# A change to a kernel

A Trainium2 kernel in raw Bass. Each change is traced through the code before it is run; then its result is given, and at the end why.

## The inputs

From the reference program:

~~~python
D_MODEL = 1024
BATCH = 1
SEQ = 1024
DEPTH = 1
DEC_BATCH = 8
DEC_SEQ = 1
PAST_LEN = 8192
PAGE_SIZE = 128
D_MIX = D_MODEL
D_HGRN = D_MIX // 2
D_S5 = D_MIX - D_HGRN
HGRN_HEAD_DIM = 128
HGRN_HEADS = D_HGRN // HGRN_HEAD_DIM
HGRN_CHUNK = 64
S5_GROUP_CH = 16
S5_GROUPS = D_S5 // S5_GROUP_CH
S5_STATE = 64
D_FF = ((8 * D_MODEL // 3 + 127) // 128) * 128
CONV_W = 3
D_IN_PROJ = 4 * D_HGRN + D_S5
ALPHA = (2 * DEPTH) ** 0.25
BETA = (8 * DEPTH) ** -0.25
LN_EPS = 1e-5
RMS_EPS = 1e-6
F_FLOOR = 1e-20
kernel_name = "hymba_hgrn2_s5_convffn_deepnorm_step"
~~~

The reference program's inputs, by name, type and shape:

~~~text
x_prompt: float32 [1, 1024, 1024]
x_sample: float32 [8, 1, 1024]
state_hgrn: float32 [1, 8, 4, 128, 128]
state_s5_re: float32 [1, 8, 32, 64]
state_s5_im: float32 [1, 8, 32, 64]
cache_ffn_conv: float32 [1, 8, 2, 5632]
w_in: float32 [1, 1024, 2560]
hgrn_lb_logits: float32 [1, 512]
hgrn_norm_g: float32 [1, 128]
s5_lambda_re: float32 [1, 32, 64]
s5_lambda_im: float32 [1, 32, 64]
s5_log_dt: float32 [1, 32]
s5_b_re: float32 [1, 32, 64, 16]
s5_b_im: float32 [1, 32, 64, 16]
s5_c_re: float32 [1, 32, 16, 64]
s5_c_im: float32 [1, 32, 16, 64]
s5_d: float32 [1, 512]
w_glu: float32 [1, 512, 512]
w_out: float32 [1, 1024, 1024]
ln1_g: float32 [1, 1024]
ln1_b: float32 [1, 1024]
w_ffn_up: float32 [1, 1024, 5632]
ffn_conv_w: float32 [1, 3, 5632]
ffn_conv_b: float32 [1, 5632]
w_ffn_down: float32 [1, 2816, 1024]
ln2_g: float32 [1, 1024]
ln2_b: float32 [1, 1024]
~~~

## The kernel

This version passes the check below. Parts that the changes do not touch are left out, as marked.

~~~python
import concourse.bass as bass
from concourse import mybir
from contextlib import ExitStack
F32 = mybir.dt.float32
F32R = mybir.dt.float32r
ALU = mybir.AluOpType
ACT = mybir.ActivationFunctionType
P = 128
D = 1024
KD = D // P
TP = 1024
NS = 8
T = TP + NS
NB = 3
CW = T // NB
# ... lines 16 to 18 left out
FF = 2816
JT = FF // P
G = 32
GC = G // HEADS
PR = GC // 2
SS = 64
L = 8
NL = TP // L
UC = NS + NL + NS
HC = NS + 1 + NL
ALPHA = 2.0 ** 0.25
# ... lines 30 to 37 stand in the diff
INV_TWO_PI = 0.15915494309189535
ROUND = 12582912.0
PI_SAFE = 3.1415925
U_N, F_N, GLU_N, OUT_N, FFN_N = 0, 4, 16, 20, 22
# ... lines 42 to 44 left out
HELD = 2 * NB
ACT_LEVEL = 6
LAST_BANKS = [3 * m + b for m, b in LAST[:HELD]]
# ... lines 48 to 53 left out
DIRECT = (14, 15)
# ... lines 55 to 83 left out
        last = len(rows_of(n)) - 1
# ... lines 85 to 108 left out
        elif step in ("a+", "b+"):
# ... lines 110 to 114 left out
        elif step in ("kt", "kv", "o"):
            o.append((step, h - 1))
        elif step in ("f0", "f1", "f2"):
# ... lines 118 to 153 left out
        elif step in ("zh", "zl"):
# ... lines 155 to 179 left out
        for step, slot in zip(S5_STEPS, S5_SLOTS[c]):
# ... lines 181 to 235 left out
        elif s[0] in parts:
# ... lines 237 to 241 left out
    return i % 6 if i else 6 + AHEAD_BANK
# ... lines 243 to 256 stand in the diff
        out += [("up", j0), ("down", q)] + [("up", j) for j in range(j0 + 1, j0 + nk)]
    return out + [("last", len(PARTS) - 1)]
STAGES = stages()
def weights_of(stage):
    kind, j = stage
    if kind == "up":
        return [("tile", j, s) for s in range(2)] if j < PLAIN else [("combo", j, x) for x in PREPARED]
    return [(kind, j, m) for m in range(KD)]
JOBS = [w for st in STAGES[1:] for w in weights_of(st)]
HI_COUNT = {w: i + 1 for i, w in enumerate(JOBS)}
LO_COUNT = {w: i + 1 for kinds in (("combo",), ("tile", "down", "last")) for i, w in enumerate(w for w in JOBS if w[0] in kinds)}
SUM_COUNT = {("combo", j, x): len(SUMS) * (j - PLAIN) + i + 1 for j in range(PLAIN, JT) for i, x in enumerate(SUMS)}
def group_count(j, name):
    return len(GROUPS) * (j - PLAIN) + [g for g, _ in GROUPS].index(name) + 1
def piece_count(j, name):
    return len(PIECES) * (j - PLAIN) + PIECES.index(name) + 1
def mix_count(j, name):
    return len(MIXES) * (j - PLAIN) + MIXES.index(name) + 1
def part_of(j):
    return max(q for q, (j0, _) in enumerate(PARTS) if j0 <= j)
# ... lines 277 to 286 left out
LOAD = load_numbers()
def slots_of(w):
    kind, j, x = w
    if kind == "combo":
        return [COMBOS.index(x)]
    if kind == "tile":
        return [4 * j + 2 * x, 4 * j + 2 * x + 1]
    return [2 * (x % 4), 2 * (x % 4) + 1]
def slot_users():
    before, user = {}, {}
# ... lines 297 to 305 left out
class Lane:
    def __init__(self, eng, own):
        self.eng, self.own, self.count, self.last = eng, own, {}, None
    def __call__(self, ins, event=None, by=1):
# ... lines 310 to 313 left out
        sem = self.own if event is None else event
        ins.then_inc(sem, by)
        key = id(sem)
        self.count[key] = self.count.get(key, 0) + by
        self.last = (sem, self.count[key])
# ... lines 319 to 323 left out
def layer(nc, xT, w_units, w_v, w_glu, w_out, w_up, w_dn, s5q, s5p, dskip, lbl, normg, lnp, convp, s0, cache_old,
          yT, hp, s5st, cache_new, hs, cache_row0):
    ctx = ExitStack()
    with ctx:
        def sb(name, shape, dt=F32, c=ctx):
            return c.enter_context(nc.sbuf_tensor(name, shape, dt))
        def sem(name):
            return ctx.enter_context(nc.semaphore(name))
        XH, XL = sb("XH", [P, KD, T], F32R), sb("XL", [P, KD, T], F32R)
        raw = [sb(f"raw{i}", [P, KD * P]) for i in range(2)]
        wh = [sb(f"wh{i}", [P, KD * P], F32R) for i in range(2)]
        p0 = ExitStack()
        WS = [sb(f"WS{i}", [P, KD * P], F32, p0) for i in range(2)]
# ... lines 337 to 344 left out
        psum = ctx.enter_context(nc.psum_tensor("psum", [P, 8, 512], F32))
# ... lines 346 to 357 left out
        E = sb("E", [P, 2, PR, NL], F32, pa)
# ... lines 359 to 380 left out
        FZ, Q, SG, K, QP, DP, SC = ([even[x], odd[x]] for x in ("FZ", "Q", "SG", "K", "QP", "DP", "SC"))
# ... lines 382 to 394 left out
        TR = sb("TR", [P, KD, T], F32R, p2)
        p2.close()
        R = sb("R", [P, KD, T])
# ... lines 398 to 401 left out
        WOL = [sb(f"WOL{m}", [P, KD * P], F32R, p2) for m in range(2, KD)]
# ... lines 403 to 409 stand in the diff
        p2.close()
# ... lines 411 to 417 stand in the diff
        yscr = nc.dram_tensor("yscr", [HEADS, P, GC * (NS + NL)], F32).ap()
# ... lines 419 to 421 left out
        def sems(names):
            return (sem(x) for x in names.split())
        def two(name):
            return [sem(f"{name}{i}") for i in range(2)]
# ... lines 426 to 450 left out
        acc1, mean1, xc1, sq1, sq1_low, sq_high = sems("acc1 mean1 xc1 sq1 sq1_low sq_high")
# ... lines 452 to 455 left out
        cp_in, cache_out = two("cp_in"), two("cache_out")
        halo, u_full, h0_ready, conv_done, silu_done = sems("halo u_full h0_ready conv_done silu_done")
        a_ready, a_hi, a_lo, row0_out = sems("a_ready a_hi a_lo row0_out")
# ... lines 459 to 465 stand in the diff
        block = ctx.enter_context(nc.Block())
        def banks(slot):
            return psum[:, 3 * slot:3 * slot + 3, 0:CW]
# ... lines 469 to 485 left out
        def blk(b):
            return slice(CW * b, CW * b + CW)
# ... lines 488 to 493 left out
        def half(buf, slot):
            return buf[slot // 2][:, HW * (slot % 2):HW * (slot % 2) + HW]
        def raw_half(x):
            i = int(x[2]) - 1
            return raw[int(x[1]) - 1][:, HW * i:HW * i + HW]
        def in_raw(n):
            return loaded[n % 2], 16 * (n // 2 + 1)
        def used(w):
            kind, j, x = w
            if kind == "combo":
                return group_done, group_count(j, [g for g, c in GROUPS if c == x][-1])
            if kind == "tile":
# ... lines 506 to 533 stand in the diff
            if n < OUT_N:
# ... lines 535 to 539 left out
        def _(sp):
# ... lines 541 to 548 left out
            def store_unit(n):
                sp.wait_ge(*evacuated(n))
                dst = uscr[n] if n < F_N else fscr[n - F_N]
# ... lines 552 to 682 left out
            def weights_in(w):
# ... lines 684 to 686 left out
                if kind == "up":
                    src, width = w_up[2 * j + x], KD * P
                else:
                    j0, nk = PARTS[j]
                    src, width = w_dn[x, :, j0 * P:(j0 + nk) * P], nk * P
# ... lines 692 to 696 left out
            def store_cache(j):
                for s in range(2):
                    sp.wait_ge(*full(j, s))
                    sp.dma_start(cache_new[2 * j + s], ub[s][:, TP:2 + T]).then_inc(cache_out[s], 16)
            def residual_in(q, m):
                if q == 0:
# ... lines 703 to 717 stand in the diff
                sp.dma_start(rscr[m], staged(m)).then_inc(rs_out[STAGE[m]], 16)
# ... lines 719 to 724 left out
            for b0, b1 in ((0, 2), (2, NB)):
                sp.wait_ge(x1_hi, KD * b1)
                for m in range(KD):
                    sp.dma_start(rscr[m][:, CW * b0:CW * b1], R[:, m, CW * b0:CW * b1]).then_inc(r_saved[b0 // 2], 16)
            for (kind, j), before, nxt in zip(STAGES[1:], STAGES, STAGES[2:] + [None]):
                if kind == "up":
                    weights_in((nxt[0], nxt[1], 0))
                    conv_params(j, 0)
                    if before[0] == "up":
                        store_cache(j - 1)
                    weights_in((nxt[0], nxt[1], 1))
# ... lines 736 to 766 stand in the diff
                    for m in range(KD):
                        sp.wait_ge(*stored_down(j - 1, m))
                    sp.wait_ge(group_done, group_count(JT - 1, GROUPS[-1][0]))
                    for m in range(KD):
                        if m >= 4:
                            weights_in(("last", j, m))
                        sp.dma_start(R[:, m, :], rscr[m]).then_inc(row_in[m], 16)
# ... lines 774 to 786 left out
        def _(act):
# ... lines 788 to 965 left out
            def hi(w):
                kind, j, x = w
                for u in BEFORE[w]:
                    if u == ("tile", 0, 0) or u == ("tile", 0, 1):
                        act.wait_ge(mm_done, FFN_N + u[2] + 1)
                    else:
                        act.wait_ge(*used(u))
                if kind == "combo" and x[0] == "A":
                    act.wait_ge(*in_raw(LOAD["up", j, int(x[1]) - 1]))
                    dst, src = half(wh, COMBOS.index(x)), raw_half(x)
                elif kind == "combo":
                    act.wait_ge(w_sum, SUM_COUNT[w])
                    i = COMBOS.index(x)
                    dst, src = half(wh, i), half(WS, i)
                elif kind == "tile":
                    act.wait_ge(*in_raw(LOAD["up", j, x]))
                    dst, src = wh[2 * j + x][:, :], raw[x][:, :]
                else:
                    act.wait_ge(*in_raw(LOAD[w]))
                    n = PARTS[j][1] * P
                    dst, src = wh[x % 4][:, 0:n], raw[x % 2][:, 0:n]
                act.activation(dst, src, ACT.Copy).then_inc(w_hi, 1)
# ... lines 988 to 1015 left out
            def evacuate_tile(j, s):
# ... lines 1017 to 1026 left out
                act.activation(b3(ub[s][:, 2:2 + T]), banks(s), ACT.Copy).then_inc(u_full, 1)
                act.activation(b3(hb[s][:, :]), banks(s), ACT.Identity, scale=cp[s][:, 2:3], bias=cp[s][:, 3:4]).then_inc(h_full[s], 1)
# ... lines 1029 to 1040 stand in the diff
                act.activation(hb[1][:, :], hb[1][:, :], ACT.Silu).then_inc(silu_done, 1)
            def gated_hi(j):
                q = part_of(j)
# ... lines 1044 to 1054 stand in the diff
                evacuate_tile(0, s)
            for (kind, j), before, nxt in zip(STAGES[1:], STAGES, STAGES[2:] + [None]):
# ... lines 1057 to 1114 stand in the diff
                        act.wait_ge(*stored_down(before[1], 7))
                    tap(j, 1)
                elif kind == "down":
                    silu(before[1])
                    for m in range(4, KD):
                        hi(("down", j, m))
                    for w in todo:
# ... lines 1122 to 1127 stand in the diff
                            gated_hi(JT - 1)
                        act.wait_ge(*in_raw(LOAD["last", j, m]))
                        n = PARTS[j][1] * P
                        act.activation(XH[:, m, 0:n], raw[m % 2][:, 0:n], ACT.Copy).then_inc(w_hi, 1)
            exp_and_ln()
            for s in range(2):
                act.wait_ge(cache_out[s], 16 * JT)
# ... lines 1135 to 1261 left out
        def _(pe):
# ... lines 1263 to 1508 left out
            def three(bank, w, k, xh, xl, start, stop, go_on=False):
                w_h, w_l = w
                for p_, (a, x) in enumerate(((w_h, xh), (w_h, xl), (w_l, xh))):
                    ins = nc.tensor.matmul(psum[:, bank, 0:CW], a[:, k * P:(k + 1) * P], x, start=(start and p_ == 0), stop=(stop and p_ == 2),
                                           skip_group_check=go_on)
                return ins
            def plain_pair(j):
                for s in range(2):
                    pe.wait_ge(*low_done(("tile", j, s)))
                    pe.wait_ge(h_full[s], j)
                    w = wh[2 * j + s], wl[2 * j + s]
                    for k in range(KD):
                        for b in range(NB):
# ... lines 1522 to 1577 stand in the diff
                for m in range(KD):
# ... lines 1579 to 1588 stand in the diff
                        for b in range(NB):
                            last = three(3 * (m % 2) + b, (wh[m % 4], wl[m % 4]), k, AH[:, k, blk(b)], AL[:, k, blk(b)], k == 0, k == nk - 1)
# ... lines 1591 to 1599 left out
            def group(i, ks):
                m, b = LAST[i]
                bank = LAST_BANKS[i % HELD]
# ... lines 1603 to 1610 stand in the diff
            def mean(b):
# ... lines 1612 to 1616 left out
                nc.tensor.matmul(psum[:, 6, 0:CW], ones_ln[:, :], R[:, KD - 1, blk(b)], start=False, stop=True).then_inc(mean2, 1)
            def variance(b):
# ... lines 1619 to 1623 left out
                nc.tensor.matmul(psum[:, 7, 0:CW], ones_ln[:, :], sqacc[:, 1, :], start=False, stop=True).then_inc(var2, 1)
            for i in range(HELD):
                m, b = LAST[i]
# ... lines 1627 to 1641 stand in the diff
                    pe.wait_ge(*low_done(("last", q, m)))
                pe.wait_ge(last_evac, i - HELD + 1)
# ... lines 1644 to 1660 left out
        def _(dve):
# ... lines 1662 to 2027 left out
            def scale_x1(b):
                def low(m):
                    dve.wait_ge(x1_hi, KD * b + m + 1)
                    me(TT(XL[:, m, blk(b)], R[:, m, blk(b)], XH[:, m, blk(b)].bitcast(F32), ALU.subtract), x1_lo)
# ... lines 2032 to 2058 left out
            scale_x1(NB - 1)
            me(dve.memset(ub[0][:, 0:2], 0.0))
# ... lines 2061 to 2079 stand in the diff
                for u in BEFORE["combo", j, x]:
                    if u == ("tile", 0, 0) or u == ("tile", 0, 1):
                        dve.wait_ge(mm_done, FFN_N + u[2] + 1)
                    else:
                        dve.wait_ge(*used(u))
                dst = half(WS, slot)
                s2, s3 = half(WS, COMBOS.index("S2")), half(WS, COMBOS.index("S3"))
                if x == "S3":
                    for s in range(2):
                        dve.wait_ge(*in_raw(LOAD["up", j, s]))
                    a, b_, op = raw_half("A11"), raw_half("A21"), ALU.subtract
                elif x == "S2":
                    dve.wait_ge(w_sum, SUM_COUNT["combo", j, "S3"])
                    a, b_, op = raw_half("A22"), s3, ALU.subtract
                elif x == "S1":
                    a, b_, op = raw_half("A21"), raw_half("A22"), ALU.add
                else:
                    dve.wait_ge(w_sum, SUM_COUNT["combo", j, "S2"])
                    a, b_, op = raw_half("A12"), s2, ALU.subtract
                TT(dst, a, b_, op).then_inc(w_sum, 1)
            def low_up(j, x):
                dve.wait_ge(w_hi, HI_COUNT["combo", j, x])
                i = COMBOS.index(x)
                src = raw_half(x) if x[0] == "A" else half(WS, i)
                TT(half(wl, i), src, half(wh, i).bitcast(F32), ALU.subtract).then_inc(c_lo, 1)
# ... lines 2105 to 2111 stand in the diff
                dve.wait_ge(cp_in[s], 16 * (j + 1))
                h_, u_, w = hb[s], ub[s], cp[s]
                STT(h_[:, 0:TP], u_[:, 1:1 + TP], w[:, 1:2], h_[:, 0:TP], ALU.mult, ALU.add)
                STT(h_[:, TP:T], w[:, 12:20], w[:, 1:2], h_[:, TP:T], ALU.mult, ALU.add).then_inc(h0_ready, 1)
                dve.wait_ge(h0_ready, 2 * j + s + 1)
                STT(h_[:, 0:TP], u_[:, 0:TP], w[:, 0:1], h_[:, 0:TP], ALU.mult, ALU.add)
# ... lines 2118 to 2188 stand in the diff
                    for m in range(KD):
                        dve.wait_ge(down_done, KD * j + m + 1)
                        dve.wait_ge(stage_in[STAGE[m]], 16 * (staged_before(j, m) + 2))
# ... lines 2192 to 2195 left out
                            TT(r, r, banks(m % 2), ALU.add).then_inc(down_evac, 1)
                        if m == 0:
# ... lines 2198 to 2213 stand in the diff
            def center(b):
# ... lines 2215 to 2262 left out
    up = [t + JT * s for t in range(JT) for s in range(2)]
# ... lines 2264 to 2296 left out
    down = [2 * t + s for s in range(2) for t in range(JT)]
    rows = cn[down].reshape(2 * FF, 2 + NS).T
# ... lines 2299 to 2303 left out
~~~

## The check

Each version is built for the chip and then run in the instruction-level simulator with its race detector on. The run must end, and the outputs must be finite and agree with the reference within bounds. A version can fail by a data race, a semaphore race, a deadlock, NaN or inf, wrong values, a read of memory that it has not written, or a refusal by the build. The simulator fills memory that was never written with NaN and refuses most reads of bytes that still belong to an earlier tile.

## Change 1, to the kernel above

~~~diff
--- before.py
+++ after.py
@@ -30,8 +30,9 @@
 LN_EPS = 1e-5
 RMS_EPS = 1e-6
 F_FLOOR = 1e-20
-PARTS = [(0, 4), (4, 4), (8, 4), (12, 5), (17, 5)]
-NK = max(n for _, n in PARTS)
+PARTS = [(0, 4), (4, 4), (8, 4), (12, 4), (16, 6)]
+NK = max(n for _, n in PARTS[:-1])
+QW = T // 4
 TWO_PI_1 = 6.28125
 TWO_PI_2 = 0.0019350051879882812
 TWO_PI_3 = 3.019916050e-07
@@ -243,14 +244,16 @@
 KH = KD // 2
 HW = KH * P
 PLAIN = 2
-COMBOS = ("A11", "A12", "S2", "S3", "S1", "A21", "S4", "A22")
-PREPARED = ("A11", "A12", "S3", "S1", "A21", "S2", "S4", "A22")
+COMBOS = ("A11", "S3", "S2", "S1", "A12", "S4", "A22")
+PREPARED = COMBOS
 SUMS = ("S3", "S2", "S1", "S4")
-GROUPS = [("P1", "A11"), ("P2", "A12"), ("E0", "A11"), ("P6", "S2"), ("E1", "A12"), ("P7", "S3"),
-          ("P5", "S1"), ("F0", "A21"), ("F1", "A22"), ("P3", "S4"), ("P4", "A22")]
-PIECES = ("P1", "U2", "E", "U4", "F", "C12")
-STAGE = (0, 1, 2, 3, 4, 0, 1, 4)
-MIXES = ("C11", "C22", "C21")
+GROUPS = [("P10", "A11"), ("P11", "A11"), ("P70", "S3"), ("P60", "S2"), ("P61", "S2"), ("P71", "S3"), ("P50", "S1"),
+          ("P51", "S1"), ("P20", "A12"), ("P21", "A12"), ("P30", "S4"), ("P31", "S4"), ("P40", "A22"), ("P41", "A22")]
+PIECES = ("P10", "P11", "U20", "U21", "U40", "U41", "C120", "C121")
+T_SUMS = ("T10", "T30", "T20", "T40", "T11", "T31", "T21", "T41")
+T_PARTS = ("T30", "T20", "T21", "T31", "T10", "T11", "T40", "T41")
+STAGE = (0, 1, 2, 3, 0, 1, 2, 3)
+MIXES = ("C220", "C221", "C110", "C111", "C210", "C211")
 def stages():
     out = [("up", j) for j in range(PARTS[0][1])]
     for q, (j0, nk) in enumerate(PARTS[1:]):
@@ -403,7 +406,9 @@
         WOH = [sb(f"WOH{m}", [P, KD * P], F32R, p2) for m in range(2, KD)]
         p2.close()
         AH, AL = sb("AH", [P, NK, T], F32R), sb("AL", [P, NK, T], F32R)
-        RS = [sb(f"RS{i}", [P, T]) for i in range(2)]
+        TH = sb("TH", [P, 4, KH, QW], F32R)
+        RS = sb("RS", [P, T])
+        sqacc = RS[:, 0:2 * CW].rearrange("p (i n) -> p i n", i=2)
         wh += [sb(f"wh{i}", [P, KD * P], F32R) for i in range(2, 4)]
         p2 = ExitStack()
         WS += [sb(f"WS{i}", [P, KD * P], F32, p2) for i in range(2, 4)]
@@ -411,7 +416,6 @@
         wl += [sb(f"wl{i}", [P, KD * P], F32R) for i in range(2, 4)]
         ub = [sb(f"ub{i}", [P, 2 + T]) for i in range(2)]
         hb = [sb(f"hb{i}", [P, T]) for i in range(2)]
-        sqacc = sb("sqacc", [P, NB - 1, CW])
         cp = [sb(f"cp{i}", [P, 20]) for i in range(2)]
         uscr = nc.dram_tensor("uscr", [HEADS, P, T], F32).ap()
         fscr = nc.dram_tensor("fscr", [3 * HEADS, P, T], F32).ap()
@@ -459,7 +463,7 @@
         w_hi, c_lo, w_lo, w_sum = sems("w_hi c_lo w_lo w_sum")
         tile_done, group_done, down_done, piece, mix = sems("tile_done group_done down_done piece mix")
         h_full = two("h_full")
-        rs_out = [sem(f"rs_out{i}") for i in range(5)]
+        rs_out = [sem(f"rs_out{i}") for i in range(4)]
         down_evac = sem("down_evac")
         r_saved = two("r_saved")
         t_sum, t_hi, t_lo = sems("t_sum t_hi t_lo")
@@ -506,28 +510,42 @@
                 return tile_done, 2 * (j - 1) + x + 1
             return down_done, KD * j + x + 1
         def staged(m):
-            return (RS[0][:, :], RS[1][:, :], ub[0][:, 2:2 + T], ub[1][:, 2:2 + T], hb[1][:, :])[STAGE[m]]
+            return (RS[:, :], ub[0][:, 2:2 + T], ub[1][:, 2:2 + T], hb[1][:, :])[STAGE[m]]
         def staged_before(q, m):
-            return q if m in (2, 3) else 2 * q + m // 5
+            return 2 * q + m // 4
         def stored_down(q, m):
             return rs_out[STAGE[m]], 16 * (staged_before(q, m) + 1)
         def full(j, s):
             if j < PLAIN:
                 return u_full, 2 * j + s + 1
-            return piece, piece_count(j, "EF"[s])
+            return (mix, mix_count(j, "C221")) if s else (piece, piece_count(j, "C121"))
         def low_done(w):
             return (c_lo if w[0] == "combo" else w_lo), LO_COUNT[w]
-        def ubb(s, b):
-            return ub[s][:, 2 + CW * b:2 + CW * b + CW]
+        def quarter(b):
+            return slice(QW * b, QW * b + QW)
+        def ubq(s, b):
+            return ub[s][:, 2 + QW * b:2 + QW * b + QW]
         def rows(buf, k0, b):
-            return buf[:, k0:k0 + KH, blk(b)]
-        T_SRC = {"T1": (0, 0), "T2": (KH, 1), "T4": (KH, 0), "T3": (0, 1)}
+            return buf[:, k0:k0 + KH, quarter(b)]
+        def t_place(x):
+            k0, b = {"T1": (0, 0), "T2": (KH, 1), "T4": (KH, 0), "T3": (0, 1)}[x[:2]]
+            return k0, 2 * int(x[2]) + b
         def t_sums(x):
-            return rows(R, *T_SRC[x])
+            return rows(R, *t_place(x))
         def t_low(x):
-            return rows(TR, *T_SRC[x])
+            return rows(TR, *t_place(x))
         def t_high(x):
-            return {"T1": rows(TR, 0, 2), "T2": rows(TR, KH, 2), "T3": rows(XH, 0, 1), "T4": rows(XL, 0, 1)}[x]
+            p = int(x[2])
+            if x[:2] in ("T3", "T2"):
+                return TH[:, 2 * p + ("T3", "T2").index(x[:2]), :, :]
+            return rows({"T1": XH, "T4": XL}[x[:2]], 0, 2 * p + 1)
+        def gated(buf, k):
+            if k < NK:
+                return {"H": AH, "L": AL}[buf][:, k, :]
+            return {"H": XH, "L": XL}[buf][:, k - NK, :]
+        held_row = JT - 2
+        def a_row(j):
+            return RS[:, :] if j == held_row else hb[0][:, :]
         def static_source(n):
             if n < GLU_N:
                 return w_units[n], KD * P
@@ -703,15 +721,15 @@
                     for i in range(2):
                         sp.wait_ge(r_saved[i], 16 * KD)
                 else:
-                    sp.wait_ge(*stored_down(q - 1, (5, 6, 2, 3, 7, 5, 6, 7)[m]))
+                    sp.wait_ge(*stored_down(q - 1, 4 + m % 4))
                 j = PARTS[q + 1][0]
-                if m in (2, 3):
+                if m in (1, 2):
                     sp.wait_ge(conv_done, 2 * j + 2)
-                    sp.wait_ge(cache_out[m - 2], 16 * (j + 1))
-                elif m == 4:
+                    sp.wait_ge(cache_out[m - 1], 16 * (j + 1))
+                elif m == 3:
                     sp.wait_ge(a_ready, j + 1)
-                elif m > 4:
-                    sp.wait_ge(*stored_down(q, (0, 1, 4)[m - 5]))
+                elif m > 3:
+                    sp.wait_ge(*stored_down(q, m - 4))
                 sp.dma_start(staged(m), rscr[m]).then_inc(stage_in[STAGE[m]], 16)
             def residual_out(q, m):
                 sp.wait_ge(down_evac, KD * q + m + 1)
@@ -736,31 +754,30 @@
                     conv_params(j, 1)
                     if nxt[0] == "down":
                         residual_in(nxt[1], 0)
-                        residual_in(nxt[1], 1)
                         weights_in(("down", nxt[1], 2))
                         weights_in(("down", nxt[1], 3))
                 elif kind == "down":
                     weights_in(("down", j, 4))
                     store_cache(before[1])
+                    residual_in(j, 1)
                     residual_in(j, 2)
-                    residual_in(j, 3)
                     weights_in(("down", j, 5))
                     residual_out(j, 0)
+                    residual_in(j, 3)
                     weights_in(("down", j, 6))
+                    residual_out(j, 1)
                     residual_in(j, 4)
-                    residual_out(j, 1)
                     weights_in(("down", j, 7))
+                    residual_out(j, 2)
                     residual_in(j, 5)
-                    residual_out(j, 2)
                     weights_in(("up", nxt[1], 0))
+                    residual_out(j, 3)
                     residual_in(j, 6)
-                    residual_out(j, 3)
                     weights_in(("up", nxt[1], 1))
                     residual_out(j, 4)
-                    residual_out(j, 5)
                     residual_in(j, 7)
-                    residual_out(j, 6)
-                    residual_out(j, 7)
+                    for m in range(5, KD):
+                        residual_out(j, m)
                 else:
                     weights_in(("last", j, 2))
                     weights_in(("last", j, 3))
@@ -1029,12 +1046,16 @@
             def take(j, name, group, s, b, bank):
                 act.wait_ge(group_done, group_count(j, group))
                 act.wait_ge(conv_done, 2 * (j - 1) + s + 1)
-                act.activation(ubb(s, b), psum[:, bank, 0:CW], ACT.Copy).then_inc(piece, 1)
+                act.activation(ubq(s, b), psum[:, bank, 0:QW], ACT.Copy).then_inc(piece, 1)
             def tap(j, s):
                 act.wait_ge(cp_in[s], 16 * (j + 1))
-                act.wait_ge(a_lo, j)
-                act.wait_ge(piece, piece_count(j, ("C12", "F")[s]))
-                act.wait_ge(mix, mix_count(j, ("C11", "C21")[s]))
+                if s == 0 and j - 1 == held_row:
+                    act.wait_ge(a_ready, j)
+                elif s == 0:
+                    act.wait_ge(a_lo, j)
+                if s == 0:
+                    act.wait_ge(piece, piece_count(j, "C121"))
+                act.wait_ge(mix, mix_count(j, ("C111", "C211")[s]))
                 act.activation(hb[s][:, :], ub[s][:, 2:2 + T], ACT.Identity, scale=cp[s][:, 2:3], bias=cp[s][:, 3:4]).then_inc(h_full[s], 1)
             def silu(j):
                 act.wait_ge(conv_done, 2 * j + 2)
@@ -1044,11 +1065,10 @@
                 act.wait_ge(a_ready, j + 1)
                 if q:
                     act.wait_ge(down_done, KD * q)
-                act.activation(AH[:, j - PARTS[q][0], :], hb[0][:, :], ACT.Copy).then_inc(a_hi, 1)
+                act.activation(gated("H", j - PARTS[q][0]), a_row(j), ACT.Copy).then_inc(a_hi, 1)
             def high(x):
-                act.wait_ge(t_sum, 4)
-                act.wait_ge(r_saved[1], 16 * KD)
-                if x in ("T3", "T4"):
+                act.wait_ge(t_sum, T_SUMS.index(x) + 1)
+                if x[:2] in ("T1", "T4"):
                     act.wait_ge(tile_done, 2 * (PLAIN - 1))
                 act.activation(t_high(x), t_sums(x), ACT.Copy).then_inc(t_hi, 1)
             for s in range(2):
@@ -1057,58 +1077,67 @@
                 todo = weights_of(nxt) if nxt else []
                 if kind == "up" and j < PLAIN:
                     silu(j - 1)
-                    high("T1")
+                    high("T30")
                     gated_hi(j - 1)
-                    high("T2")
-                    for w in todo[:2]:
+                    for x in T_PARTS[1:4]:
+                        high(x)
+                    for w in todo[:4]:
                         hi(w)
                     evacuate_tile(j, 0)
-                    for w in todo[2:6]:
+                    for w in todo[4:6]:
                         hi(w)
                     evacuate_tile(j, 1)
                     for w in todo[6:]:
                         hi(w)
                 elif kind == "up":
-                    bank = 6 + (j - PLAIN) % 2
-                    if before[0] == "down":
-                        act.wait_ge(*stored_down(before[1], 2))
-                    take(j, "P1", "P1", 0, 0, bank)
+                    after = before[0] == "down"
+                    if after:
+                        act.wait_ge(*stored_down(before[1], 5))
+                    take(j, "P10", "P10", 0, 0, 6)
                     if j == PLAIN:
-                        high("T3")
-                    after = before[0] == "down"
+                        high("T10")
+                    take(j, "P11", "P11", 0, 2, 7)
+                    if j == PLAIN:
+                        high("T11")
                     if nxt[0] == "up" and not after:
                         hi(todo[0])
+                    if after:
+                        act.wait_ge(*stored_down(before[1], 6))
+                    take(j, "U20", "P60", 1, 0, 6)
                     if not after:
                         silu(j - 1)
-                    else:
-                        act.wait_ge(*stored_down(before[1], 3))
-                    take(j, "U2", "P6", 1, 0, bank)
-                    gated_hi(j - 1)
-                    act.wait_ge(cache_out[0], 16 * j)
-                    take(j, "E", "E1", 0, 2, 4)
+                    take(j, "U21", "P61", 1, 2, 7)
+                    if j - 1 != held_row:
+                        gated_hi(j - 1)
+                    if nxt[0] == "up" and after:
+                        hi(todo[0])
                     if j == PLAIN:
-                        high("T4")
-                    early = 2 if j == PLAIN else 3
+                        high("T40")
+                        high("T41")
                     if nxt[0] == "up":
-                        for w in todo[int(not after):early]:
-                            hi(w)
+                        hi(todo[1])
+                        take(j, "U40", "P50", 1, 1, 6)
+                        act.wait_ge(cache_out[1], 16 * j)
+                        hi(todo[2])
+                        take(j, "U41", "P51", 1, 3, 7)
+                        hi(todo[3])
+                        hi(todo[4])
                     else:
                         hi(todo[0])
-                    take(j, "U4", "P5", 1, 1, bank)
+                        take(j, "U40", "P50", 1, 1, 6)
+                        act.wait_ge(cache_out[1], 16 * j)
+                        take(j, "U41", "P51", 1, 3, 7)
+                        hi(todo[1])
+                    take(j, "C120", "P30", 0, 1, 6)
+                    act.wait_ge(cache_out[0], 16 * j)
+                    take(j, "C121", "P31", 0, 3, 7)
                     if nxt[0] == "up":
-                        for w in todo[early:6]:
-                            hi(w)
-                    else:
-                        hi(todo[1])
-                    act.wait_ge(cache_out[1], 16 * j)
-                    take(j, "F", "F1", 1, 2, 5)
-                    if nxt[0] == "down":
+                        hi(todo[5])
+                    elif nxt[0] == "down":
                         hi(todo[2])
-                    take(j, "C12", "P3", 0, 1, bank)
                     tap(j, 0)
                     if nxt[0] == "up":
                         hi(todo[6])
-                        hi(todo[7])
                     elif nxt[0] == "down":
                         hi(todo[3])
                     if after:
@@ -1122,6 +1151,7 @@
                         hi(w)
                 else:
                     act.wait_ge(group_done, group_count(JT - 1, GROUPS[-1][0]))
+                    gated_hi(held_row)
                     for m in range(2, KD):
                         if m == 4:
                             silu(JT - 1)
@@ -1522,56 +1552,61 @@
                             last = three(3 * s + b, w, k, XH[:, k, blk(b)], XL[:, k, blk(b)], k == 0, k == KD - 1)
                     last.then_inc(tile_done, 1)
             def sources(name, k):
-                if name in ("P4", "P5", "P6", "P7"):
-                    x = {"P4": "T4", "P5": "T1", "P6": "T2", "P7": "T3"}[name]
+                p = int(name[2])
+                if name[:2] in ("P4", "P5", "P6", "P7"):
+                    x = {"P4": "T4", "P5": "T1", "P6": "T2", "P7": "T3"}[name[:2]] + name[2]
                     return t_high(x)[:, k, :], t_low(x)[:, k, :]
-                k0, b = {"P1": (0, 0), "P2": (KH, 0), "P3": (KH, 1), "E0": (0, 2), "E1": (KH, 2), "F0": (0, 2), "F1": (KH, 2)}[name]
-                return XH[:, k0 + k, blk(b)], XL[:, k0 + k, blk(b)]
+                k0, b = {"P1": (0, 0), "P2": (KH, 0), "P3": (KH, 1)}[name[:2]]
+                return XH[:, k0 + k, quarter(2 * p + b)], XL[:, k0 + k, quarter(2 * p + b)]
+            def quarters(bank, w, k, xh, xl, start, stop, go_on):
+                w_h, w_l = w
+                for p_, (a, x) in enumerate(((w_h, xh), (w_h, xl), (w_l, xh))):
+                    ins = nc.tensor.matmul(psum[:, bank, 0:QW], a[:, k * P:(k + 1) * P], x, start=(start and p_ == 0), stop=(stop and p_ == 2),
+                                           skip_group_check=go_on)
+                return ins
             def up_pair(j, before):
                 e = j - PLAIN
-                acc = 6 + e % 2
                 for name, combo in GROUPS:
                     pe.wait_ge(*low_done(("combo", j, combo)))
-                    if name == "P1":
-                        if e >= 2:
-                            pe.wait_ge(piece, piece_count(j - 2, "C12"))
+                    product_of, p = name[:2], int(name[2])
+                    if product_of == "P1":
+                        if e:
+                            pe.wait_ge(piece, piece_count(j - 1, f"C12{p}"))
+                        elif p == 0:
+                            pe.wait_ge(xc1, KD * NB)
                         else:
-                            pe.wait_ge(xc1, KD * NB)
                             pe.wait_ge(rstd1, NB)
-                    elif name == "P2":
+                    elif product_of == "P2":
                         if before[0] == "down":
                             pe.wait_ge(down_evac, KD * (before[1] + 1) - 1)
                         elif e:
-                            pe.wait_ge(mix, mix_count(j - 1, "C11"))
+                            pe.wait_ge(mix, mix_count(j - 1, f"C11{p}"))
                         else:
                             pe.wait_ge(h_full[0], PLAIN)
-                    elif name == "E0":
+                    elif product_of == "P7":
                         if before[0] == "down":
                             pe.wait_ge(down_evac, KD * (before[1] + 1))
                         elif e:
-                            pe.wait_ge(piece, piece_count(j - 1, "E"))
+                            pe.wait_ge(mix, mix_count(j - 1, f"C21{p}"))
                         else:
                             pe.wait_ge(h_full[1], PLAIN)
-                    elif name == "P6":
-                        pe.wait_ge(piece, piece_count(j, "P1"))
-                    elif name == "P7" and e:
-                        pe.wait_ge(mix, mix_count(j - 1, "C21"))
-                    elif name == "P5":
-                        pe.wait_ge(piece, piece_count(j, "U2"))
-                    elif name == "F0" and e:
-                        pe.wait_ge(piece, piece_count(j - 1, "F"))
-                    elif name == "P3":
-                        pe.wait_ge(piece, piece_count(j, "U4"))
-                    elif name == "P4":
-                        pe.wait_ge(mix, mix_count(j, "C22"))
-                    if e == 0 and name in ("P4", "P5", "P6", "P7"):
-                        pe.wait_ge(t_lo, {"P5": 1, "P6": 2, "P7": 3, "P4": 4}[name])
-                    bank = {"P1": acc, "P6": acc, "P5": acc, "P3": acc, "P2": 0, "P7": 3, "P4": 3, "E0": 4, "E1": 4, "F0": 5, "F1": 5}[name]
+                    elif product_of == "P6":
+                        pe.wait_ge(piece, piece_count(j, f"P1{p}"))
+                    elif product_of == "P5":
+                        pe.wait_ge(piece, piece_count(j, f"U2{p}"))
+                    elif product_of == "P3":
+                        pe.wait_ge(piece, piece_count(j, f"U4{p}"))
+                    else:
+                        pe.wait_ge(mix, mix_count(j, f"C22{p}"))
+                    if e == 0 and product_of in ("P4", "P5", "P6", "P7"):
+                        x = {"P4": "T4", "P5": "T1", "P6": "T2", "P7": "T3"}[product_of] + name[2]
+                        pe.wait_ge(t_lo, T_PARTS.index(x) + 1)
+                    bank = {"P1": 6, "P6": 6, "P5": 6, "P3": 6, "P2": 0, "P7": 3, "P4": 3}[product_of] + p
                     i = COMBOS.index(combo)
                     w = half(wh, i), half(wl, i)
-                    new, end = name not in ("P6", "P5", "P3", "P4", "E1", "F1"), name not in ("E0", "F0")
+                    go_on = product_of in ("P6", "P5", "P3", "P4")
                     for k in range(KH):
-                        last = three(bank, w, k, *sources(name, k), new and k == 0, end and k == KH - 1, name in ("P6", "P5", "P3", "P4"))
+                        last = quarters(bank, w, k, *sources(name, k), not go_on and k == 0, k == KH - 1, go_on)
                     last.then_inc(group_done, 1)
             def down(q, before):
                 j0, nk = PARTS[q]
@@ -1579,10 +1614,9 @@
                     pe.wait_ge(*low_done(("down", q, m)))
                     if m == 0:
                         pe.wait_ge(a_lo, j0 + nk)
-                        pe.wait_ge(mix, mix_count(before[1], "C11"))
+                        pe.wait_ge(mix, mix_count(before[1], "C111"))
                     elif m == 1:
-                        pe.wait_ge(mix, mix_count(before[1], "C21"))
-                        pe.wait_ge(piece, piece_count(before[1], "F"))
+                        pe.wait_ge(mix, mix_count(before[1], "C211"))
                     else:
                         pe.wait_ge(down_evac, KD * q + m - 1)
                     for k in range(nk):
@@ -1603,8 +1637,8 @@
                 for k in ks:
                     r = slice(k * P, (k + 1) * P)
                     w_h, w_l = (wh[m][:, r], wl[m][:, r]) if m < 2 else (XH[:, m, r], XL[:, m, r])
-                    for p_, (w, x) in enumerate(((w_h, AH), (w_h, AL), (w_l, AH))):
-                        last = nc.tensor.matmul(psum[:, bank, 0:CW], w, x[:, k, blk(b)],
+                    for p_, (w, x) in enumerate(((w_h, "H"), (w_h, "L"), (w_l, "H"))):
+                        last = nc.tensor.matmul(psum[:, bank, 0:CW], w, gated(x, k)[:, blk(b)],
                                                 start=(k == 0 and p_ == 0), stop=(k == nk - 1 and p_ == 2))
                 if k == nk - 1:
                     last.then_inc(last_done, 1)
@@ -1627,15 +1661,15 @@
                 if b == 0:
                     pe.wait_ge(*low_done(("last", q, m)))
                 if i == 0:
-                    pe.wait_ge(a_lo, j0 + nk - 1)
-                    pe.wait_ge(mix, mix_count(JT - 1, "C11"))
+                    pe.wait_ge(a_lo, held_row)
+                    pe.wait_ge(mix, mix_count(JT - 1, "C111"))
                 if i == NB:
-                    pe.wait_ge(mix, mix_count(JT - 1, "C21"))
-                    pe.wait_ge(piece, piece_count(JT - 1, "F"))
-                group(i, range(nk - 1))
-            pe.wait_ge(a_lo, JT)
-            for i in range(HELD):
-                group(i, [nk - 1])
+                    pe.wait_ge(mix, mix_count(JT - 1, "C211"))
+                group(i, range(NK))
+            for k in range(NK, nk):
+                pe.wait_ge(a_lo, j0 + k + 1)
+                for i in range(HELD):
+                    group(i, [k])
             for i in range(HELD, len(LAST)):
                 m, b = LAST[i]
                 if b == 0:
@@ -2061,19 +2095,19 @@
             me(dve.memset(ub[1][:, 0:2], 0.0), halo)
             def combine(dst, a, b_, op):
                 dve.tensor_tensor(dst, a, b_, op).then_inc(t_sum, 1)
-            def low(x, count):
-                dve.wait_ge(t_hi, count)
+            def low(x):
+                dve.wait_ge(t_hi, T_PARTS.index(x) + 1)
                 dve.tensor_tensor(t_low(x), t_sums(x), t_high(x).bitcast(F32), ALU.subtract).then_inc(t_lo, 1)
-            def combine_rows(part):
-                b11, b12, b21, b22 = rows(R, 0, 0), rows(R, 0, 1), rows(R, KH, 0), rows(R, KH, 1)
+            def combine_rows(p, part):
+                b11, b12, b21, b22 = rows(R, 0, 2 * p), rows(R, 0, 2 * p + 1), rows(R, KH, 2 * p), rows(R, KH, 2 * p + 1)
                 if part == 0:
-                    dve.wait_ge(r_saved[0], 16 * KD)
+                    dve.wait_ge(r_saved[p], 16 * KD)
                     combine(b11, b12, b11, ALU.subtract)
                     combine(b12, b22, b12, ALU.subtract)
                     return
-                dve.wait_ge(t_sum, 1)
+                dve.wait_ge(t_sum, 4 * p + 1)
                 combine(b22, b22, b11, ALU.subtract)
-                dve.wait_ge(t_sum, 3)
+                dve.wait_ge(t_sum, 4 * p + 3)
                 combine(b21, b21, b22, ALU.subtract)
             def add_up(j, x):
                 slot = COMBOS.index(x)
@@ -2105,7 +2139,7 @@
             def gated_lo(j):
                 dve.wait_ge(a_hi, j + 1)
                 k = j - PARTS[part_of(j)][0]
-                TT(AL[:, k, :], hb[0][:, :], AH[:, k, :].bitcast(F32), ALU.subtract).then_inc(a_lo, 1)
+                TT(gated("L", k), a_row(j), gated("H", k).bitcast(F32), ALU.subtract).then_inc(a_lo, 1)
             def conv(j, s):
                 dve.wait_ge(h_full[s], j + 1)
                 dve.wait_ge(*full(j, s))
@@ -2118,71 +2152,87 @@
                 STT(h_[:, TP:T], w[:, 4:12], w[:, 0:1], h_[:, TP:T], ALU.mult, ALU.add).then_inc(conv_done, 1)
             def gate(j):
                 dve.wait_ge(silu_done, j + 1)
-                TT(hb[0][:, :], hb[0][:, :], hb[1][:, :], ALU.mult).then_inc(a_ready, 1)
-            def c11(j):
-                dve.wait_ge(group_done, group_count(j, "P2"))
-                dve.wait_ge(piece, piece_count(j, "P1"))
-                TT(ubb(0, 0), ubb(0, 0), psum[:, 0, 0:CW], ALU.add).then_inc(mix, 1)
-            def c22(j):
-                dve.wait_ge(group_done, group_count(j, "P7"))
-                dve.wait_ge(piece, piece_count(j, "U4"))
-                TT(ubb(1, 1), ubb(1, 1), psum[:, 3, 0:CW], ALU.add).then_inc(mix, 1)
-            def c21(j):
-                dve.wait_ge(group_done, group_count(j, "P4"))
-                dve.wait_ge(piece, piece_count(j, "U2"))
-                TT(ubb(1, 0), ubb(1, 0), psum[:, 3, 0:CW], ALU.add).then_inc(mix, 1)
-            combine_rows(0)
+                if j == held_row:
+                    dve.wait_ge(*stored_down(len(PARTS) - 2, 4))
+                TT(a_row(j), hb[0][:, :], hb[1][:, :], ALU.mult).then_inc(a_ready, 1)
+            def c11(j, p):
+                dve.wait_ge(group_done, group_count(j, f"P2{p}"))
+                dve.wait_ge(piece, piece_count(j, f"P1{p}"))
+                TT(ubq(0, 2 * p), ubq(0, 2 * p), psum[:, p, 0:QW], ALU.add).then_inc(mix, 1)
+            def c22(j, p):
+                dve.wait_ge(group_done, group_count(j, f"P7{p}"))
+                dve.wait_ge(piece, piece_count(j, f"U4{p}"))
+                TT(ubq(1, 2 * p + 1), ubq(1, 2 * p + 1), psum[:, 3 + p, 0:QW], ALU.add).then_inc(mix, 1)
+            def c21(j, p):
+                dve.wait_ge(group_done, group_count(j, f"P4{p}"))
+                dve.wait_ge(piece, piece_count(j, f"U2{p}"))
+                TT(ubq(1, 2 * p), ubq(1, 2 * p), psum[:, 3 + p, 0:QW], ALU.add).then_inc(mix, 1)
+            combine_rows(0, 0)
             conv(0, 0)
             for (kind, j), before, nxt in zip(STAGES[1:], STAGES, STAGES[2:] + [None]):
                 k = nxt[1] if nxt and nxt[0] == "up" else None
                 if kind == "up" and j < PLAIN:
                     conv(j - 1, 1)
-                    combine_rows(1)
+                    combine_rows(0, 1)
                     gate(j - 1)
-                    low("T1", 1)
+                    low("T30")
                     gated_lo(j - 1)
-                    low("T2", 2)
+                    low("T20")
+                    combine_rows(1, 0)
+                    combine_rows(1, 1)
                     low_up(k, "A11")
-                    low_up(k, "A12")
                     add_up(k, "S3")
+                    low("T21")
+                    low("T31")
                     add_up(k, "S2")
-                    conv(j, 0)
                     low_up(k, "S3")
                     add_up(k, "S1")
+                    low_up(k, "S2")
+                    conv(j, 0)
                     low_up(k, "S1")
-                    low_up(k, "A21")
+                    low_up(k, "A12")
                     add_up(k, "S4")
-                    for x in PREPARED[5:]:
-                        low_up(k, x)
+                    low_up(k, "S4")
+                    low_up(k, "A22")
                 elif kind == "up":
                     if before[0] == "up":
                         conv(j - 1, 1)
+                        if j == PLAIN:
+                            low("T10")
+                            low("T11")
+                        if k:
+                            low_up(k, "A11")
+                        gate(j - 1)
+                    if j - 1 != held_row:
+                        gated_lo(j - 1)
+                    if k:
+                        if before[0] == "down":
+                            low_up(k, "A11")
+                        add_up(k, "S3")
+                        add_up(k, "S2")
                     if j == PLAIN:
-                        low("T3", 3)
-                    c11(j)
-                    if k and before[0] == "up":
-                        low_up(k, "A11")
-                    if before[0] == "up":
-                        gate(j - 1)
-                    gated_lo(j - 1)
-                    if k and before[0] == "down":
-                        low_up(k, "A11")
-                    if j == PLAIN:
-                        low("T4", 4)
+                        low("T40")
+                        low("T41")
+                    c22(j, 0)
+                    if k:
+                        low_up(k, "S3")
+                    c22(j, 1)
+                    if k:
+                        add_up(k, "S1")
+                        low_up(k, "S2")
+                    c11(j, 0)
+                    if k:
+                        low_up(k, "S1")
+                    c11(j, 1)
                     if k:
                         low_up(k, "A12")
-                        for x in SUMS[:3]:
-                            add_up(k, x)
-                    c22(j)
+                        add_up(k, "S4")
+                    c21(j, 0)
                     if k:
-                        for x in PREPARED[2:5]:
-                            low_up(k, x)
-                        add_up(k, "S4")
-                        low_up(k, "S2")
-                    c21(j)
+                        low_up(k, "S4")
+                    c21(j, 1)
                     conv(j, 0)
                     if k:
-                        low_up(k, "S4")
                         low_up(k, "A22")
                 elif kind == "down":
                     conv(before[1], 1)
@@ -2198,16 +2248,18 @@
                             gate(before[1])
                         elif m == 5:
                             low_up(k, "A11")
+                            add_up(k, "S3")
                         elif m == 6:
-                            low_up(k, "A12")
-                            for x in SUMS[:2]:
-                                add_up(k, x)
+                            add_up(k, "S2")
+                            low_up(k, "S3")
+                            add_up(k, "S1")
+                            low_up(k, "S2")
                         elif m == 7:
-                            add_up(k, "S1")
                             add_up(k, "S4")
-                            for x in PREPARED[2:]:
+                            for x in ("S1", "A12", "S4", "A22"):
                                 low_up(k, x)
                 else:
+                    gated_lo(held_row)
                     conv(JT - 1, 1)
                     gate(JT - 1)
                     gated_lo(JT - 1)
~~~

### Trace

1. Hunks in the diff's order.
- Constants: `PARTS` ends in `(16, 6)`, `NK` is 4, `QW` is 258. `COMBOS` has seven entries without A21 and `PREPARED = COMBOS`. `GROUPS`, `PIECES`, `MIXES`, `T_SUMS`, `T_PARTS` and `STAGE` are rewritten.
- SBUF: `TH` is added, `RS` becomes one buffer, `sqacc` becomes a view of it, and AH and AL shrink to four rows.
- Helpers: quarters replace blocks, and `gated` and `a_row` are added.
- SP: the residual order changes to four staging slots.
- ACT: `take`, `tap`, `high` and the stage order change.
- PE: `up_pair` works by quarter on banks 0-1, 3-4 and 6-7. The last stage uses six rows.
- DVE: `combine_rows`, `low`, `c11`, `c22`, `c21`, and the order of `add_up` and `low_up` change.

2. T sums. `combine_rows(0, 0)` writes T10 then T30, and `(0, 1)` writes T20 then T40. The same for p=1 gives T11, T31, T21, T41, which is `T_SUMS`. The waits `4 * p + 1` and `4 * p + 3` name T1 and T2 of that half. ACT issues `high` as T30, T20, T21, T31, T10, T11, T40, T41, and DVE issues `low` in that same order, so `T_PARTS` counts match. Half 0 covers columns 0-515, inside the 0-687 saved under `r_saved[0]`. Half 1 covers 516-1031 and waits `r_saved[1]` as well.

3. Does `high` overwrite live data? T1 goes to XH rows 0-3 of quarters 1 and 3, and T4 to XL there. The direct sources read rows 0-3 of quarters 0 and 2 only (P1), or rows 4-7 (P2, P3). The plain tiles finish first by `act.wait_ge(tile_done, 2 * (PLAIN - 1))`. Closed.

4. PSUM. Bank 6+p takes P1, P6, P5, P3. Each later product waits for the `piece` of the previous evacuation. Bank 3+p takes P7 and then P4 after `mix` C22p. Bank p takes P2. Only the first product in a bank starts a group, so the written bits stay set for the adding products, as the Trainium skill's PSUM page describes. U4+P7 gives C22 and U2+P7+P4 gives C21. The `take` order P10, P11, U20, U21, U40, U41, C120, C121 matches `PIECES`, and DVE's c22, c11, c21 match `MIXES`.

5. Residual staging. For q=3, m=4 is the eighth use of slot 0, and `stored_down(3, 4)` is `16 * (2*3 + 1 + 1)` = 128. `gate(20)` waits for it before writing RS. `gated_lo(held_row)` precedes the second-norm use of `sqacc`. RS columns 0-687 are within its 1032. Rows 4 and 5 of the last part go to XH and XL rows 0 and 1 after `group_done` of the last group; the held weights use rows 2 to 7. Closed.

6. Where do the weight sums live? `WS += [... p2)]` is followed by `p2.close()` and then `wl += [...]` of equal size, so `wl[2]` and `wl[3]` lie on `WS[2]` and `WS[3]`. The sums are overwritten in place by `TT(half(wl, i), src, half(wh, i).bitcast(F32), ALU.subtract)`. `WS[0]` and `WS[1]` are in `p0`; its close is in lines left out.

7. Can `WS[0:2]` be separate? Bytes per partition before the change:
- XH and XL 66048, raw 8192, wh 16384, R 33024
- AH and AL 41280, RS 8256, wl 16384
- ub 8272, hb 8256, sqacc 2752, cp 160

The total is 209008. Two separate WS buffers add 8192, giving 217200. The Trainium skill's SBUF page leaves about 208 KiB after the descriptor scratch. So `WS[0:2]` must share bytes. All other listed buffers except `sqacc`, which is too small, are live beside the sums, so the only overlay that keeps a sum until its low half is formed is `wl[0:2]`. The old order agrees: S2 was low-split sixth although its product came fourth, always after `add_up(k, "S4")`.

The new listed total adds TH 16512 and drops 8256 (AH and AL), 4128 and 2752, which is 210384. That leaves about 2,400 bytes for constants in unseen lines. The unseen constants prevent a full sum.

8. Now the order around S2, slot 2, which is the first half of `WS[1]`, the same bytes as the first half of `wl[1]`. S4 is `a, b_, op = raw_half("A12"), s2, ALU.subtract`, with `s2 = half(WS, COMBOS.index("S2"))`. It needs the full sum. S3 is safe: `add_up(k, "S2")` precedes `low_up(k, "S3")` in every branch.

For S2 the new code has:
- plain stage (k=2): `low_up(k, "S2")`, `conv(j, 0)`, S1, A12, then `add_up(k, "S4")`
- up stage (k=3 at j=2): `low_up(k, "S2")`, c11, S1, c11, A12, then `add_up(k, "S4")`
- down stage: `low_up(k, "S2")` at m=6, `add_up(k, "S4")` at m=7

In all three the low split has replaced the sum. S4 becomes A12 minus the rounding remainder of S2. Every P3, and so every C12 quarter, is then wrong by A-weight size.

9. Is that read also unordered? The S4 add waits `w_sum` for S2, which names the add that made the sum, not the low split that follows it. The low split increments `c_lo`, which DVE does not wait for before S4.

At k=2, `conv(1, 0)` lies between and waits `h0_ready`, raised by a DVE instruction after the split. As the DVE queue is in order, that may cover it.

At j=2, k=3, the waits between are as follows. The c11 waits are on `group_done` and `piece` of j=2. The `low_up` waits on `w_hi` are raised by ACT after sums or raw loads. The S4 slot's `BEFORE` waits concern the previous user's group. None depends on `c_lo` of ("combo", 3, "S2"): PE uses that value only in P60 and P61 of pair 3, later. So a DVE write and a DVE read of the same bytes have no semaphore between them.

10. Does queue order close it? The Trainium skill's VectorE page says the DRAIN does not make a same-engine read after write safe, and that a semaphore or an intervening DVE op removes the stale read on the chip. Four ops stand between, so silicon would read the remainder. This kernel nevertheless orders distant DVE reads by semaphore, such as `dve.wait_ge(w_sum, SUM_COUNT["combo", j, "S2"])` and `h0_ready`, even with other ops between. This is what a detector that needs explicit edges demands.

11. Weighing. The wrong S4 holds on every schedule. Its values are compared only at the end. The unordered read of S2's overwritten half occurs at pair 2 already, during the run. The forecast is that the race detector stops at that DVE pair; should it accept queue order, the finite outputs would differ from the reference. The chief uncertainty is the unseen close of `p0`, which the byte count supports.

Verdict before the run: it fails with a data race (chance of passing: 17 in 100).

### Result

The version read memory that it had not written, or went out of bounds.

~~~text
RuntimeError: Attempt to read data for sbuf tensor WS1 (id: 13) accessed memory that's potentially conflicting with
  - wl1 (line 332, 
~~~

## Trying a fix

Step 8 found it. The message, cut after `(line 332, `, refuses a read of `WS1` against `wl1`: likely the S4 add reading slot 2 after `low_up(k, "S2")`. All three branches need `add_up(k, "S4")` first; the low splits must keep their `LO_COUNT` order.

~~~diff
--- before.py
+++ after.py
@@ -2188,9 +2188,9 @@
                     low_up(k, "S3")
                     add_up(k, "S1")
+                    add_up(k, "S4")
                     low_up(k, "S2")
                     conv(j, 0)
                     low_up(k, "S1")
                     low_up(k, "A12")
-                    add_up(k, "S4")
                     low_up(k, "S4")
                     low_up(k, "A22")
@@ -2220,4 +2220,5 @@
                     if k:
                         add_up(k, "S1")
+                        add_up(k, "S4")
                         low_up(k, "S2")
                     c11(j, 0)
@@ -2227,5 +2228,4 @@
                     if k:
                         low_up(k, "A12")
-                        add_up(k, "S4")
                     c21(j, 0)
                     if k:
@@ -2254,8 +2254,7 @@
                             low_up(k, "S3")
                             add_up(k, "S1")
-                            low_up(k, "S2")
                         elif m == 7:
                             add_up(k, "S4")
-                            for x in ("S1", "A12", "S4", "A22"):
+                            for x in ("S2", "S1", "A12", "S4", "A22"):
                                 low_up(k, x)
                 else:
~~~

S4 now reads a whole S2 sum in every branch, and the orders of `SUMS` and `PREPARED` stand. The risk is deadlock: in an up stage the earlier S4 add likely waits for P31 of pair j. P31 needs U41 and the products before it, none of which needs C11 or the S2 split of pair k. In the plain stage it waits for a tile that `conv(j, 0)` needs anyway. No bytes are added. A second fault in the rewritten staging or left-out lines remains possible. Chance of passing: 72 in 100.

The patched version passed the check.

The pass confirms the order S4 add before S2 split; no hunk was tested alone, and the patched version was not run on a chip. It cures the fault. The split and low-half order is kept, but in an up stage `c11(j, 0)` now sits behind the S4 add's wait. That this wait is for P31 of pair j is a guess at left-out lines. If it is, `c11(j, 0)` closes no cycle, since P31 of pair j does not need C11 of pair j.

## Why change 1 failed

The rule comes from the printed check: most reads of bytes that still belong to an earlier tile are refused. Before change 1 each branch made the S4 sum ahead of the S2 split, and that order protected the shared bytes.

A chip would be harmed too (not run): at least one VectorE instruction stands between write and read in each branch, so S4 would be A12 minus the rounding remainder, and C12 would be wrong.

The trace in hindsight. Steps 7 and 8 found the overlay and the order that fails, and their byte counts (209008, 217200, 210384) recount correctly. Step 11 went wrong in its forecast "that the race detector stops at that DVE pair", with wrong finite outputs as the alternative. It assumed that the misplaced read would run as an ordinary finite one. The check as printed says the simulator "refuses most reads of bytes that still belong to an earlier tile", and `half(WS, COMBOS.index("S2"))` names WS1 after `half(wl, i)` was written. VectorE takes both in program order, so the refusal does not depend on the schedule.

Step 11 also put the stop at pair 2. The k = 2 order in the plain stage already reads the lost sum, ahead of the VectorE code for stage 2.

Step 10's claim that the detector demands explicit edges between these VectorE instructions rested on how the kernel is written, not on a printed rule; no run shows it for a write followed by a read. The patched version no longer has that pair. It has the reverse, the S4 add reading `s2` before `low_up` overwrites it with no wait on that add, and it passed.

To carry over. When a change reorders work on buffers laid over one another, list, for the same bytes, every read through the old name that follows a write through the new one with no write through the old name in between. If one remains and a wait orders it after that write, forecast the simulator's refusal of that read ahead of wrong values.
